# A change to a kernel

A Trainium2 kernel in raw Bass. Each change is traced through the code before it is run; then its result is given, and at the end why.

## The inputs

From the reference program:

~~~python
D_MODEL = 1024
BATCH = 1
SEQ = 256
DEPTH = 2
DN_HEADS = 8
DN_HEAD_DIM = 128
DN_WIDTH = DN_HEADS * DN_HEAD_DIM
DN_CONV = 4
DN_CHUNK = 64
SWA_Q_HEADS = 16
SWA_KV_HEADS = 2
SWA_HEAD_DIM = 64
SWA_GROUP = SWA_Q_HEADS // SWA_KV_HEADS
SWA_WIDTH = SWA_Q_HEADS * SWA_HEAD_DIM
SWA_KV_WIDTH = SWA_KV_HEADS * SWA_HEAD_DIM
WINDOW = 128
SWA_BLOCK = 128
ROPE_THETA = 500000.0
ROPE_DIM = SWA_HEAD_DIM // 4
D_FF = 2816
FFN_CONV = 3
EPS = 1e-6
IN_SIZES = (3 * DN_WIDTH, DN_WIDTH, DN_HEADS, DN_HEADS, SWA_WIDTH, SWA_KV_WIDTH, SWA_KV_WIDTH, D_MODEL, D_MODEL)
IN_TOTAL = 4 * DN_WIDTH + 2 * DN_HEADS + SWA_WIDTH + 2 * SWA_KV_WIDTH + 2 * D_MODEL
ATT_HEADS = 8
ATT_HEAD_DIM = 64
ATT_WIDTH = ATT_HEADS * ATT_HEAD_DIM
IDX_HEADS = 4
IDX_DIM = 64
TOPK_MAX = 256
Q_BLOCK = 128
M_HEADS = 4
M_HEAD_DIM = 128
M_WIDTH = M_HEADS * M_HEAD_DIM
CHUNK = 128
CONV_K = 4
ROPE_THETA_2 = 10000.0
_drawn_inputs = setup_inputs
def setup_inputs(seed=0):
    out = dict(first_inputs(seed))
    for name, value in second_inputs(seed + 1).items():
        if name != "x":
            out[name + "_2"] = value
    return out
def setup_inputs(seed=0):
    import zlib
    import numpy as np
    out = dict(_drawn_inputs(seed))
    spreads = {}
    factors = {'norm_mix': 2.865,
     'dn_norm': 3.683,
     'swa_q_norm': 8.0,
     'swa_k_norm': 8.0,
     'ffn_conv_b': 3.102,
     'ffn1_norm_2': 4.249,
     'mix_norm_2': 2.928,
     'conv_b_2': 25.696,
     'q_norm_2': 8.0,
     'k_norm_2': 8.0,
     'm_norm_2': 6.422,
     'ffn2_norm_2': 6.161}
    for name, (base, spread) in spreads.items():
        noise = np.random.default_rng([zlib.crc32(name.encode()), seed]).standard_normal(out[name].shape)
        drawn = base * np.exp(spread * noise) if base else spread * noise
        out[name] = jnp.asarray(drawn.astype(out[name].dtype))
    for name, factor in factors.items():
        out[name] = (out[name] * factor).astype(out[name].dtype)
    return out
~~~

## The kernel

This version passes the check below. Parts that the changes do not touch are left out, as marked.

~~~python
from contextlib import ExitStack
import numpy as np
import concourse.bass as bass
from concourse import mybir
F32 = mybir.dt.float32
I32 = mybir.dt.int32
F32R = mybir.dt.float32r
ALU = mybir.AluOpType
ACT = mybir.ActivationFunctionType
AXX = mybir.AxisListType.X
P = 128
T = 256
D = 1024
KT = D // P
LAYERS = 2
# ... lines 16 to 24 left out
NS = 3
TOPK = T // 4
# ... lines 27 to 41 stand in the diff
    c[:, C_IDENT:C_IDENT + P] = i == j
    c[:, C_ONES:C_ONES + P] = 1.0
    c[:, C_TRIU:C_TRIU + P] = i <= j
    c[:, C_BLK:C_BLK + P] = (i // 64) == (j // 64)
    for at, half in ((C_PERM1, 8), (C_PERM2, 32)):
        m = np.zeros((P, P), np.float32)
        for base in (0, 64):
            for r in range(half):
                m[base + r + half, base + r] = -1.0
# ... lines 51 to 59 stand in the diff
    c[:, C_SIN2:C_SIN2 + T] = np.sin(ang)
    c[:, C_SWA:C_SWA + P] = np.where(j <= i, 0.0, NEG)
    c[:, C_SWA + P:C_SWA + 2 * P] = np.where(j > i, 0.0, NEG)
    c[:, C_SWA + 2 * P:C_SWA + 3 * P] = np.where(j <= i, 0.0, NEG)
    c[:, C_CAUS:C_CAUS + P] = np.where(j <= i, 0.0, NEG)
    c[:, C_CAUS + 2 * P:C_CAUS + 3 * P] = np.where(j <= i, 0.0, NEG)
    inv1 = (500000.0 ** (-np.arange(8, dtype=np.float32) / np.float32(8))).astype(np.float32)
    lane = np.arange(P) % 64
    c[:, C_COL + COL_EPS] = EPS
    c[:, C_COL + COL_QS] = np.log(128.0 ** -0.5)
# ... lines 70 to 75 stand in the diff
VC = dict(ffn_conv=0, ffn_conv_b=66)
VD = dict(ffn1_norm_2=0, mix_norm_2=8, ffn2_norm_2=16, conv_w_2=24, conv_b_2=56, q_norm_2=64, k_norm_2=65, m_norm_2=66)
# ... lines 78 to 85 left out
SIDE = [(0, 2), (0, 3)] + [(0, i) for i in range(8, 24)] + [(1, i) for i in range(24)]
def side_after(chunks):
    even = lambda chunks_, loads: [i * chunks_ // loads for i in range(loads)]
    at = {}
# ... lines 90 to 128 left out
def build(nc, a, out):
# ... lines 130 to 149 left out
    R = {key: r for r, key in enumerate(k for k in turns if k[0] not in unbanked)}
    with ExitStack() as ctx:
        def sb(name, *shape, dt=F32):
            return ctx.enter_context(nc.sbuf_tensor(name, list(shape), dt))
        bank = [ctx.enter_context(nc.psum_tensor(f"bank{i}", [P, 512], F32)) for i in range(8)]
        L, B = bank[0:2], bank[2:8]
        LV = [b[:, :].rearrange("p (m t) -> p m t", m=2) for b in L]
# ... lines 157 to 162 left out
        ccol = sb("ccol", P, KT)
        modc = sb("modc", P, 48)
        scol = sb("scol", P, 16)
        cosr = sb("cosr", P, T)
        sinr = sb("sinr", P, T)
# ... lines 168 to 183 left out
        acc = sb("acc", P, 2, D)
        acc_at = nc.sbuf_base - 4 * 2 * D
        side = [sb(f"side{i}", P, 2 * D) for i in range(2)]
        def ar(at, *shape):
            n = int(np.prod(shape))
            v = arena[:, at:at + n]
            if len(shape) == 2:
                return v.rearrange("p (a b) -> p a b", a=shape[0])
            if len(shape) == 3:
                return v.rearrange("p (a b c) -> p a b c", a=shape[0], b=shape[1])
            return v
        qkv = ar(0, 24, T)
# ... lines 196 to 201 stand in the diff
        CV, RV = ar(10240, 2, 512), ar(11264, 2, 512)
        T1, TU, TL = ar(16384, 2, 512), ar(17408, 2, 512), ar(18432, 2, 512)
        flat = lambda v: v.rearrange("p a b -> p (a b)")
        RSQ = [flat(gab[:, 2 * j:2 * j + 2, :]) for j in range(4)] + [flat(gbb[:, 4:6, :])]
        rtmp = flat(gbb[:, 6:8, :])
        xin2 = ar(6144, 2, D)
# ... lines 208 to 214 left out
        XV = ar(11264, 2, 512)
# ... lines 216 to 238 left out
        IT = zf[:, 1152:1920].rearrange("p (a b) -> p a b", a=2)
# ... lines 240 to 253 left out
        def k(at, n=P):
            return K[:, at:at + n]
        def col(i):
            return K[:, C_COL + i:C_COL + i + 1]
        ident, ones = k(C_IDENT), k(C_ONES)
        def vc(tile, l, row):
            return vcol[:, VT[tile, l], row:row + 1]
        VT = {(t_, l): (3 * l + t_ if t_ < 3 else 6 + l) for t_ in range(4) for l in range(LAYERS)}
        def bcast(v, n):
# ... lines 263 to 268 stand in the diff
        x_landed = sem("x_landed")
        k_landed = sem("k_landed")
# ... lines 271 to 276 left out
        mod_summed = sem("mod_summed")
        head_sum_done = sem("head_sum_done")
        decay_sums = sem("decay_sums")
# ... lines 280 to 286 stand in the diff
        step_done = sem("step_done")
        osum_done = sem("osum_done")
        rope_sum = sem("rope_sum")
        rope_turned = sem("rope_turned")
# ... lines 291 to 310 left out
        side_landed = [ctx.enter_context(nc.semaphore(f"side_landed{i}")) for i in range(2)]
        side_summed = sem("side_summed")
# ... lines 313 to 335 left out
        d_gcc = sem("d_gcc")
        d_coef = sem("d_coef")
# ... lines 338 to 343 stand in the diff
        rope_added = sem("rope_added")
        rows_masked = sem("rows_masked")
# ... lines 346 to 375 left out
        w_copied = sem("w_copied")
        in_copied = sem("in_copied")
# ... lines 378 to 389 left out
        offdiag_ready = sem("offdiag_ready")
# ... lines 391 to 400 left out
        rope_squared = sem("rope_squared")
        w_landed = [ctx.enter_context(nc.semaphore(f"weights_landed{i}")) for i in range(NS)]
        v_chain, a_chain = vector_order, scalar_order
# ... lines 404 to 410 left out
        def release(key):
            kind, l, i = key
            if kind == "adr":
                return mod_ready, GROUPS.index((l, i)) + 1
            if kind == "qkv":
                return conv_done, 12 * l + i + 1
            if kind == "qk":
                return conv_scaled, 4 * l + i + 1
            if kind in ("aq", "qi"):
                return q_scaled, 3 * l + 2 * (kind == "qi") + i + 1
            if kind == "om":
                return om_scaled, 2 * l + i + 1
            if kind in ("swq", "z", "ga", "gb", "vm"):
                return in_copied, INC[key]
            if kind in ("dno", "swo"):
                return merged, 8 * l + 4 * (kind == "swo") + i + 1
            if kind == "wo":
                return x_done, X0["wo", l] + 2 * i + 2
            if kind == "out":
                return x_done, X0["out", l] + i + 1
            if kind == "ua":
                return fconv_done, FP * l + i + 1
            fi = {"ul": l, "g1": 2 + 2 * l, "u1": 2 + 2 * l, "g2": 3 + 2 * l, "u2": 3 + 2 * l}[kind]
            if kind[0] == "g":
                return gate_scaled, FP * (fi - 2) + i + 1
            return hidden_ready, FP * fi + i + 1
# ... lines 437 to 441 left out
        PLACE, PREV, last_in = {}, {}, {}
        for key in R:
            at = key[2] % 3 if key[0] == "qkv" else R[key] % 2
# ... lines 445 to 447 left out
        rope_bank = [L[1 - R["adr", l, 3] % 2] for l in range(LAYERS)]
# ... lines 449 to 462 left out
        for l in range(LAYERS):
            for tile, rows in ((0, VA), (1, VB), (2, VC), (3, VD)):
                for name, r0 in rows.items():
                    src = a[name][l]
                    if name in ("swa_q_norm", "swa_k_norm", "q_norm_2", "k_norm_2"):
                        src = src.rearrange("(a n) -> a n", a=1)
# ... lines 469 to 471 left out
                    if name == "conv_w_2":
                        src = src.rearrange("k a (j p) -> (k a j) p", p=P)
                    elif name == "m_norm_2":
                        pass
                    elif len(src.shape) == 2:
                        src = src.rearrange("k (j p) -> (k j) p", p=P)
# ... lines 478 to 480 left out
        for at, name, n in ((R_ALOG, "dn_a_log", 16), (R_DTB, "dn_dt_bias", 16), (R_SINK, "swa_sinks", 32), (R_GB, "gate_b_2", 16)):
# ... lines 482 to 486 left out
        KV_AHEAD = ((0,), (1, 2), (3,), ())
# ... lines 488 to 571 left out
        def _(pe):
# ... lines 573 to 676 left out
            def rope_turn_late(l, j):
                n = 5 * l + j
                pe.wait_ge(rope_normed, n + 1)
                if j:
                    pe.wait_ge(rope_added, n)
                else:
                    pe.wait_ge(rope_factor, 5 * l + 5)
                src = swq[:, 2 * j:2 * j + 2, :] if j < 4 else kd[:, :, :]
                mm(rope_bank[l][:, :], k(C_PERM1), src, start=True, stop=True).then_inc(rope_turned, 1)
                cnt["rn"] += 1
                cnt["rp"] += 1
# ... lines 688 to 715 left out
            def weigh(hh, n, store, v_of):
                banks = store[4]
                pe.wait_ge(probs_copied, n + 1)
                pair, nb = cnt["pv"] // 2, len(banks)
# ... lines 720 to 801 left out
            def last_down(kc, l, fi, summed):
                wh, wl = down_start(kc, l, FP - 1, fi)
                for u in range(4):
# ... lines 805 to 811 left out
                    if summed is not None and u >= 2:
                        sum_pair(summed, u - 2)
                if summed is not None:
                    sum_pair(summed, 2)
                    sum_pair(summed, 3)
# ... lines 817 to 842 stand in the diff
                    at = 2 * (c % 4) + m
                    for t in range(KT):
                        last = mm(L[r % 2][:, at:at + 1], w[:, t, m * P:(m + 1) * P], ccol[:, t:t + 1], start=(t == 0), stop=(t == KT - 1))
# ... lines 846 to 850 left out
            def reduce_start(g, made):
                r = R["adr", 0, g]
                for c in made:
                    for m in range(2):
                        at = 2 * (c % 4) + m
                        last = mm(L[r % 2][:, at:at + 1], acc[:, g, at * P:(at + 1) * P], ones[:, 0:1], start=True, stop=True)
                last.then_inc(mod_summed, 1)
            pe.wait_ge(c_landed, 48)
            tr(L[1][:, 0:KT], crow[0:KT, :], ident[0:KT, 0:KT]).then_inc(c_turned, 1)
# ... lines 860 to 870 left out
            for j in range(2):
                pe.wait_ge(side_landed[j], 16)
# ... lines 873 to 879 left out
            mm(B[2][:, T:2 * T], ones[0:1, :], posf[0:1, :], start=True, stop=True).then_inc(start_transposed, 1)
# ... lines 881 to 883 left out
            for l in range(LAYERS):
# ... lines 885 to 891 left out
                for i in range(4):
# ... lines 893 to 895 left out
                    for n in (8 * l + 2 * i, 8 * l + 2 * i + 1):
# ... lines 897 to 899 left out
                        mm(B[n % 2][:, :], ones, HSQ[:, n % 8, :], start=True, stop=True).then_inc(head_sum_done, 1)
                if l == 0:
                    pe.wait_ge(k_landed, 16)
# ... lines 903 to 909 stand in the diff
                for g in range(4):
# ... lines 911 to 917 stand in the diff
                    for j in range(4):
                        mm(B[b + 1][:, j * P:(j + 1) * P], qkv[:, 8 + h0 + j, tk], qkv[:, h0 + j, tk], start=True, stop=True)
                    for j in range(4):
# ... lines 921 to 936 stand in the diff
                        tr(for_k[:, j * P:(j + 1) * P], qkv[:, 8 + h0 + j, tk], ident)
# ... lines 938 to 997 stand in the diff
                    for j in range(4):
                        last = mm(B[hh][:, j * P:(j + 1) * P], Y[:, hh, j, :], VX[:, hh, j, :], start=True, stop=True)
                    last.then_inc(step_done, 1)
                for hh in range(2):
                    pe.wait_ge(y_updated, last_level + 3 + hh)
# ... lines 1003 to 1020 left out
                pe.wait_ge(rope_added, 5 * l + 5)
# ... lines 1022 to 1044 left out
            for l in range(LAYERS):
# ... lines 1046 to 1075 left out
                def index(hh):
                    if hh >= 2:
                        pe.wait_ge(index_read, 4 * l + hh - 1)
                    b, lo = B[hh % 2], 64 * (hh % 2)
                    kk = kd[lo:lo + 64, 1, :]
                    mm(b[:, 0:P], swq[lo:lo + 64, 4 + hh // 2, 0:P], kk[:, 0:P], start=True, stop=True)
                    mm(b[:, P:3 * P], swq[lo:lo + 64, 4 + hh // 2, P:T], kk, start=True, stop=True).then_inc(index_done, 1)
# ... lines 1083 to 1139 left out
        def _(dve):
            v = nc.vector
            count = [0]
            def then(*ins):
                for i in ins:
                    i.then_inc(v_chain, 1)
                count[0] += len(ins)
                dve.wait_ge(v_chain, count[0])
# ... lines 1148 to 1177 left out
                v.tensor_tensor(cols, L[R["adr", l, g] % 2][:, 0:KT], vcol[:, va, KT * g:KT * g + KT], ALU.add).then_inc(mod_ready, 1)
# ... lines 1179 to 1313 left out
            def attention_gated(l, last_copies):
# ... lines 1315 to 1322 left out
                def out_low(i):
                    dve.wait_ge(out_rounded, 4 * l + i + 1)
                    pair = slice(2 * i, 2 * i + 2)
# ... lines 1326 to 1407 left out
            for l in range(LAYERS):
# ... lines 1409 to 1429 left out
                v.tensor_tensor(sm2(0, 8), sm2(3, 8), over(nea[:, 8 * l:8 * l + 8], 2), ALU.mult).then_inc(d_glog, 1)
# ... lines 1431 to 1439 left out
                rope_piece = lambda j: swq[:, 2 * j:2 * j + 2, :] if j < 4 else kd[:, :, :]
                halves_of = lambda ap: ap.rearrange("p (m t) -> p m t", m=2)
                def rope_norm(j):
                    dve.wait_ge(rope_factor, 5 * l + j + 1)
# ... lines 1444 to 1458 stand in the diff
                f4 = lambda ap: ap.rearrange("p (a b) -> p a b", a=4)
                def exponents(g):
# ... lines 1461 to 1471 left out
                    v.tensor_tensor(tl, over(k(C_ML), 4), t1, ALU.subtract).then_inc(d_exponent, 1)
                def rows(g):
# ... lines 1474 to 1476 left out
                    then(v.tensor_tensor(QM[:, g, :, :], f4(B[b + 1][:, :]), f4(TU[:, g % 2, :]), ALU.mult),
                         v.tensor_tensor(LL[:, g, :, :], f4(B[b + 2][:, :]), bcast(beta[:, c, h0:h0 + 4], P), ALU.mult))
                    if c == 1:
# ... lines 1480 to 1505 stand in the diff
                    dve.wait_ge(kv_transposed, 4 * l + g + 1)
# ... lines 1507 to 1522 stand in the diff
                    for n in range(first, past):
                        dst, b = places[n]
                        dve.wait_ge(step_done, 12 * l + n + 1)
                        v.tensor_copy(dst, f4(B[b][:, :])).then_inc(step_copied, 1)
# ... lines 1527 to 1530 left out
                def split_merge(i):
                    dve.wait_ge(merge_rounded, 4 * l + i + 1)
                    pair = slice(2 * i, 2 * i + 2)
                    v.tensor_tensor(h_low[:, pair, :], mrg[:, pair, :], h_high[:, pair, :].bitcast(F32), ALU.subtract).then_inc(merge_split, 1)
                for i in range(4):
# ... lines 1536 to 1539 left out
                    v.tensor_tensor(mrg[:, 2 * i:2 * i + 2, :], LV[R[key] % 2], gab[:, 2 * i:2 * i + 2, :], ALU.mult).then_inc(merged, 1)
                for i in range(4):
# ... lines 1542 to 1547 left out
                    v.tensor_tensor(mrg[:, 2 * i:2 * i + 2, :], mrg[:, 2 * i:2 * i + 2, :], y2, ALU.add).then_inc(merged, 1)
# ... lines 1549 to 1551 left out
                for i in range(4):
# ... lines 1553 to 1555 left out
                    for m in range(2):
                        t = 2 * i + m
                        v.scalar_tensor_tensor(out=x[:, t, :], in0=LV[R[key] % 2][:, m, :], scalar=modc[:, 16 + t:17 + t],
                                                   in1=x[:, t, :], op0=ALU.mult, op1=ALU.add).then_inc(x_done, 1)
# ... lines 1560 to 1592 left out
            for l in range(LAYERS):
# ... lines 1594 to 1640 left out
                def index(hh):
                    dve.wait_ge(index_read, 4 * l + hh + 1)
                    ins = []
                    for c, cols in ((0, slice(0, P)), (1, slice(P, 3 * P))):
                        src, w = IT[:, hh % 2, cols], wi[:, c, hh:hh + 1]
                        if hh:
                            ins.append(v.scalar_tensor_tensor(out=IX[:, cols], in0=src, scalar=w, in1=IX[:, cols], op0=ALU.mult, op1=ALU.add))
                        else:
                            ins.append(v.tensor_scalar(IX[:, cols], src, w, None, ALU.mult))
                    then(ins[0])
                    ins[1].then_inc(index_added, 1)
                    dve.wait_ge(index_added, 4 * l + hh + 1)
# ... lines 1653 to 1735 left out
        def _(act):
            a_ = nc.scalar.activation
            count = [0]
            def then(*ins):
                for i in ins:
                    i.then_inc(a_chain, 1)
                count[0] += len(ins)
                act.wait_ge(a_chain, count[0])
# ... lines 1744 to 1830 left out
            def round_pair(store):
                high, banks = store[2], store[4]
                pair = pairs[0]
# ... lines 1834 to 1890 left out
            for l in range(LAYERS):
# ... lines 1892 to 1910 left out
                a_(kd[:, :, :], B[2][:, :].rearrange("p (g t) -> p g t", g=2), ACT.Copy).then_inc(in_copied, 1)
                vb = VT[1, l]
                for i in range(13):
# ... lines 1914 to 1916 left out
                    if l == 0 and i == 0:
                        act.wait_ge(start_v, 3)
                        then(a_(sinr[:, :], ta, ACT.Sin))
                        a_(cosr[:, :], tc_, ACT.Sin, bias=col(COL_HPI), scale=-1.0).then_inc(start_a, 1)
                    if i >= 1:
                        silu_of_conv(12 * l + i - 1, qkv[:, 2 * i - 2:2 * i, :])
                for i in range(4):
                    split(SI["z", l, i] + 2)
                    act.wait_ge(chunk_multiplied, M["z", l, i] + 1)
                    a_(zbuf[:, 2 * i:2 * i + 2, :], LV[R["z", l, i] % 2], ACT.Silu).then_inc(in_copied, 1)
                nc.scalar.preload_act_table_set("natural_log_exp_and_others")
                for i in range(4):
                    split(min(SI["swq", l, i] + 2, SI["swq", l, 3] + 1))
                    act.wait_ge(chunk_multiplied, M["swq", l, i] + 1)
                    a_(swq[:, 2 * i:2 * i + 2, :], LV[R["swq", l, i] % 2], ACT.Copy).then_inc(in_copied, 1)
# ... lines 1932 to 1938 left out
                for g in range(4):
# ... lines 1940 to 1943 left out
                        kcs = sm(8, 8)[:, 4 * g:4 * g + 4]
                        then(a_(kcs, kcs, ACT.Exp))
                    else:
                        then(a_(QD[:, g - 2, :, :], B[3 * (g % 2)][:, :].rearrange("p (a b) -> p a b", a=4), ACT.Exp))
                    a_(tl, tl, ACT.Exp).then_inc(d_exp, 1)
                    for j in range(g, g + 1 + (g == 3)):
# ... lines 1950 to 1970 stand in the diff
                        for j in (2 * (i % 2), 2 * (i % 2) + 1):
                            a_(b[:, 2 * j:2 * j + 2, :], b[:, 2 * j:2 * j + 2, :], ACT.Sigmoid).then_inc(gates_ready, 1)
                    split(SI["dno", l, i] + 2)
                for i in range(4):
                    split(SI["swo", l, i] + 2)
                    act.wait_ge(merged, 8 * l + 4 + i + 1)
                    a_(h_high[:, 2 * i:2 * i + 2, :], mrg[:, 2 * i:2 * i + 2, :], ACT.Copy).then_inc(merge_rounded, 1)
# ... lines 1978 to 1990 left out
            for l in range(LAYERS):
# ... lines 1992 to 2018 left out
                def values_out(i):
                    key = ("vm", l, i)
                    split(SI[key] + 3)
                    src = LV[R[key] % 2].rearrange("p c (h e) -> p c h e", h=2)
# ... lines 2023 to 2088 left out
        def _(pool):
            g_ = nc.gpsimd
            def rope_squares(pieces, squares):
                for j, src, ready, n in pieces:
                    pool.wait_ge(ready, n)
                    g_.tensor_tensor(squares[j].rearrange("p (m t) -> p m t", m=2), src, src, ALU.mult).then_inc(rope_squared, 1)
            pooled = [0]
            def then(*ins):
                for i in ins:
                    i.then_inc(pool_order, 1)
                pooled[0] += len(ins)
                pool.wait_ge(pool_order, pooled[0])
            def side_sum(j):
                n = GROUPS.index((SIDE[j][0], SIDE[j][1] // 4))
                pool.wait_ge(side_landed[j % 2], 16 * (j // 2 + 1))
                if n >= 2:
                    pool.wait_ge(mod_summed, n - 1)
# ... lines 2106 to 2110 left out
                g_.tensor_tensor(acc[:, n % 2, c0:c0 + 256], w[:, 0, :], w[:, 1, :], ALU.add).then_inc(side_summed, 1)
            pool.wait_ge(c_ready, 1)
            pool.wait_ge(k_landed, 16)
            for l in range(LAYERS):
                for i in range(8):
# ... lines 2116 to 2122 left out
                    g_.tensor_tensor(HSQ[:, i, :].rearrange("p (m t) -> p m t", m=2), qq, qq, ALU.mult).then_inc(head_squared, 1)
                for n in range(8 * l, 8 * l + 8):
                    i = n % 8
                    pool.wait_ge(head_factor, n + 1)
# ... lines 2127 to 2141 stand in the diff
                    g_.tensor_tensor(OSQ[:, i, :].rearrange("p (m t) -> p m t", m=2), o, o, ALU.mult).then_inc(out_squared, 1)
                pool.wait_ge(mod_summed, 6 * l + 4)
# ... lines 2144 to 2166 left out
~~~

## The check

Each version is built for the chip and then run in the instruction-level simulator with its race detector on. The run must end, and the outputs must be finite and agree with the reference within bounds. A version can fail by a data race, a semaphore race, a deadlock, NaN or inf, wrong values, a read of memory that it has not written, or a refusal by the build. The simulator fills memory that was never written with NaN and refuses most reads of bytes that still belong to an earlier tile. The race detector takes semaphore waits and drains, with what follows from them, as order. Queue order serves between TensorE's matmuls and transposes, except in the row-tile case below; on another engine it does not order a compute instruction's write after an earlier compute instruction's read, whatever the distance. It also counts as data races, when nothing orders them, two engines on one PSUM bank and 32-partition quadrant, reads included; two matmuls from different row tiles of one tiling mode into one bank and quadrant; and two Pool instructions in which different Q7 cores both read or both write the same 16 partitions, the cores being counted from each operand's start partition. A wait on an engine's compute instruction covers its earlier compute instructions. Most reads of SBUF or PSUM bytes last written under another tensor's name are refused, padding included.

## Change 1, to the kernel above

~~~diff
--- before.py
+++ after.py
@@ -27,15 +27,16 @@
 C_IDENT, C_ONES, C_TRIU, C_BLK, C_PERM1, C_PERM2 = (i * P for i in range(6))
 C_MU = 6 * P
 C_LV = 7 * P
-LEVELS = 7
-C_COS2 = C_LV + LEVELS * P
+BLOCK = 16
+LEVELS = (4, 5)
+C_COS2 = C_LV + len(LEVELS) * P
 C_SIN2 = C_COS2 + T
 C_CAUS = C_SIN2 + T
 C_SWA = C_CAUS + 2 * P
 C_ML = C_CAUS
 C_COL = C_SWA + 3 * P
-COL_EPS, COL_QS, COL_INV, COL_HPI, COL_ONE, COL_KS = range(6)
-C_ALL = C_COL + 8
+COL_EPS, COL_QS, COL_INV, COL_HPI, COL_ONE, COL_KS, COL_LOW, COL_HIGH, COL_MLOW, COL_MHIGH = range(10)
+C_ALL = C_COL + 10
 def shape_constants():
     c = np.zeros((P, C_ALL), np.float32)
     i, j = np.arange(P)[:, None], np.arange(P)[None, :]
@@ -51,9 +52,9 @@
                 m[base + r, base + r + half] = 1.0
         c[:, at:at + P] = m
     c[:, C_MU:C_MU + P] = np.where(j >= i, 0.0, NEG)
-    for s in range(LEVELS):
+    for n, s in enumerate(LEVELS):
         w = 1 << s
-        c[:, C_LV + s * P:C_LV + (s + 1) * P] = (i // (2 * w) == j // (2 * w)) & (i // w % 2 == 1) & (j // w % 2 == 0)
+        c[:, C_LV + n * P:C_LV + (n + 1) * P] = (i // (2 * w) == j // (2 * w)) & (i // w % 2 == 1) & (j // w % 2 == 0)
     inv2 = (10000.0 ** (-np.arange(32, dtype=np.float32) / np.float32(32))).astype(np.float32)
     ang = (np.arange(T, dtype=np.float32)[None, :] * inv2[np.arange(P) % 32][:, None]).astype(np.float32)
     c[:, C_COS2:C_COS2 + T] = np.cos(ang)
@@ -70,6 +71,9 @@
     c[:, C_COL + COL_INV] = np.where(lane < 16, inv1[lane % 8], 0.0)
     c[:, C_COL + COL_HPI] = np.pi / 2
     c[:, C_COL + COL_ONE] = 1.0
+    second = (np.arange(P) % 32 >= BLOCK).astype(np.float32)
+    c[:, C_COL + COL_LOW], c[:, C_COL + COL_HIGH] = 1.0 - second, second
+    c[:, C_COL + COL_MLOW], c[:, C_COL + COL_MHIGH] = second - 1.0, -second
     return c
 VA = dict(b_ada=0, norm_mix=48, norm_ffn=56, dn_norm=64, swa_q_norm=65, swa_k_norm=66)
 VB = dict(dn_conv=0)
@@ -196,6 +200,9 @@
         QM, LL, LO = ar(6144, 4, 4, P), ar(8192, 4, 4, P), ar(10240, 4, 4, P)
         Y, YT, W = ar(12288, 4, 4, P), ar(14336, 4, 4, P), ar(16384, 4, 4, P)
         KX, VX = ar(18432, 4, 4, P), ar(20480, 4, 4, P)
+        gathered, turned_blocks = ar(20480, 512), ar(20992, 512)
+        inverse, product = ar(21504, BLOCK, BLOCK), ar(21760, 256)
+        spread, spread_turned = ar(22016, 512), ar(22528, 512)
         QD = gbb[:, 0:4, :].rearrange("p (g a) (c t) -> p g (a c) t", g=2, c=2)
         U, S1, WT, oT = ar(8192, 4, 4, P), ar(14336, 2, 4, P), ar(16384, 2, 4, P), ar(10240, HD, T)
         OSQ = ar(12288, 4, 512)
@@ -263,6 +270,14 @@
             return v.unsqueeze(2).to_broadcast([P, v.shape[1], n])
         def over(v, n):
             return v.unsqueeze(1).to_broadcast([P, n, v.shape[1]])
+        def block_rows(g, q):
+            rows_of = slice(32 * q, 32 * q + 32)
+            to = gathered[rows_of, :].rearrange("p (c s m) -> p s c m", c=BLOCK, s=2)[:, :, :, 4 * g:4 * g + 4]
+            return to, LL[rows_of, g, :, rows_of].rearrange("p j (s c) -> p s c j", s=2)
+        def block_place(q):
+            rows_of = slice(32 * q, 32 * q + 32)
+            to = Y.rearrange("p g j t -> p (g j) t")[rows_of, :, rows_of].rearrange("p m (s r) -> p m s r", s=2)
+            return to, spread_turned[rows_of, :].rearrange("p (r s m) -> p m s r", r=BLOCK, s=2)
         def sem(name):
             return ctx.enter_context(nc.semaphore(name))
         inputs_landed = sem("inputs_landed")
@@ -280,7 +295,6 @@
         prep_done = sem("prep_done")
         winv_done = sem("winv_done")
         yinv_done = sem("yinv_done")
-        yt_first = sem("yt_first")
         yt_turned = sem("yt_turned")
         yt_copied = sem("yt_copied")
         kv_transposed = sem("kv_transposed")
@@ -338,6 +352,10 @@
         d_exponent = sem("d_exponent")
         d_rows = sem("d_rows")
         y_updated = sem("y_updated")
+        y_zeroed = sem("y_zeroed")
+        blocks_gathered = sem("blocks_gathered")
+        blocks_inverted = sem("blocks_inverted")
+        mod_copied = sem("mod_copied")
         kv_ready = sem("kv_ready")
         step_copied = sem("step_copied")
         rope_normed = sem("rope_normed")
@@ -817,26 +835,26 @@
             def mod_reduce(l, g):
                 n = GROUPS.index((l, g))
                 pe.wait_ge(side_summed, 4 * n - 2)
-                if PREV["adr", l, g] is not None:
+                if g == 3:
+                    pe.wait_ge(mod_copied, 2 * l + 2)
+                elif PREV["adr", l, g] is not None:
                     pe.wait_ge(*release(PREV["adr", l, g]))
                 for m in range(KT):
                     last = mm(L[R["adr", l, g] % 2][:, m:m + 1], acc[:, n % 2, m * P:(m + 1) * P], ones[:, 0:1], start=True, stop=True)
                 last.then_inc(mod_summed, 1)
-            def mod_whole(l, c):
-                j, g = SIDE.index((l, c)), c // 4
-                r = R["adr", l, g]
-                if c % 4 == 0:
-                    pe.wait_ge(*release(PREV["adr", l, g]))
-                pe.wait_ge(side_landed[j % 2], 16 * (j // 2 + 1))
-                w = side[j % 2][:, :].rearrange("p (t n) -> p t n", t=KT)
-                for m in range(2):
-                    at = 2 * (c % 4) + m
+            def mod_pair(l, pair):
+                r = R["adr", l, 3]
+                if pair == 0:
+                    pe.wait_ge(*release(PREV["adr", l, 3]))
+                else:
+                    pe.wait_ge(mod_copied, 2 * l + 1)
+                for half in range(2):
+                    j = SIDE.index((l, 12 + 2 * pair + half))
+                    pe.wait_ge(side_landed[j % 2], 16 * (j // 2 + 1))
+                    w = side[j % 2][:, :].rearrange("p (t n) -> p t n", t=KT)
                     for t in range(KT):
-                        last = mm(L[r % 2][:, at:at + 1], w[:, t, m * P:(m + 1) * P], ccol[:, t:t + 1], start=(t == 0), stop=(t == KT - 1))
-                last.then_inc(side_summed, 1)
-                if c % 4 == 3:
-                    pe.wait_ge(side_summed, j + 1)
-                    mm(L[r % 2][:, KT:KT + 1], ident, ones[:, 0:1], start=True, stop=True).then_inc(mod_summed, 1)
+                        last = mm(L[r % 2][:, half * T:(half + 1) * T], ccol[:, t:t + 1].to_broadcast([P, P]), w[:, t, :], start=(t == 0), stop=(t == KT - 1))
+                    last.then_inc(side_summed, 1)
             def weigh_start(c, w, used):
                 r = R["adr", 0, c // 4]
                 for m in range(2):
@@ -903,7 +921,6 @@
                 pe.wait_ge(d_glog, l + 1)
                 glog = sm2(0, 8)
                 mm(B[5][:, 0:16], k(C_TRIU), sm(0), start=True, stop=True).then_inc(decay_sums, 1)
-                mod_whole(l, 12)
                 pe.wait_ge(head_normed, 8 * l + 8)
                 pe.wait_ge(silu_done, 12 * l + 12)
                 pe.wait_ge(d_gcc, l + 1)
@@ -911,7 +928,6 @@
                     c, h0, b = g // 2, 4 * (g % 2), 3 * (g % 2)
                     tk = slice(c * P, c * P + P)
                     if g >= 2:
-                        mod_whole(l, 11 + g)
                         pe.wait_ge(d_rows, 4 * l + g - 1)
                     for j in range(4):
                         mm(B[b][:, j * P:(j + 1) * P], glog[:, c, h0 + j:h0 + j + 1].to_broadcast([P, P]), k(C_TRIU), start=True, stop=True)
@@ -921,16 +937,17 @@
                         last = mm(B[b + 2][:, j * P:(j + 1) * P], qkv[:, 8 + h0 + j, tk], qkv[:, 8 + h0 + j, tk], start=True, stop=True)
                     last.then_inc(prep_done, 1)
                     rope_sum_late(l, g)
-                mod_whole(l, 15)
                 rope_sum_late(l, 4)
+                mod_pair(l, 0)
+                mod_pair(l, 1)
                 def kv_turn(g):
                     c, h0 = g // 2, 4 * (g % 2)
                     tk = slice(c * P, c * P + P)
                     for_k, for_v = (B[3], B[5]) if g % 2 == 0 else (B[0], B[1])
                     if g == 0:
-                        pe.wait_ge(yt_copied, 4 * (LEVELS - 2) * (l + 1))
+                        pe.wait_ge(yt_copied, 12 * (l + 1))
                     if g == 1:
-                        pe.wait_ge(w_copied, 4 * (LEVELS - 1) * (l + 1))
+                        pe.wait_ge(w_copied, 12 * (l + 1))
                     if g >= 2:
                         pe.wait_ge(kv_ready, 4 * l + g - 1)
                     for j in range(4):
@@ -938,60 +955,70 @@
                     for j in range(4):
                         last = tr(for_v[:, j * P:(j + 1) * P], qkv[:, 16 + h0 + j, tk], ident)
                     last.then_inc(kv_transposed, 1)
-                def turned_back(s, g):
-                    tn = 4 * ((LEVELS - 2) * l + s - 1) + g
-                    pe.wait_ge(y_updated, 4 * (LEVELS * l + s) + g + 1)
-                    if s > 1 or g >= 2:
-                        pe.wait_ge(yt_copied, tn - 1)
+                def turned_back(k_, g):
+                    n = 12 * l + 4 * k_ + g
+                    pe.wait_ge(y_updated, 16 * l + 4 + (4 * (k_ - 1) + g + 1 if k_ else 0))
+                    if k_ or g >= 2:
+                        pe.wait_ge(yt_copied, n - 1)
                     for j in range(4):
-                        last = tr(B[3 + 2 * (g % 2)][:, j * P:(j + 1) * P], Y[:, g, j, :], ident)
+                        b_ = B[3 + 2 * (g % 2)]
+                        if k_ < 2:
+                            last = tr(b_[:, j * P:(j + 1) * P], Y[:, g, j, :], ident)
+                        else:
+                            last = tr(b_[0:64, j * 64:(j + 1) * 64], Y[0:64, g, j, 0:64], ident[0:64, 0:64])
                     last.then_inc(yt_turned, 1)
-                for s in range(LEVELS):
+                def offdiag_times(k_, g):
+                    n = 12 * l + 4 * k_ + g
+                    if k_ < 2:
+                        pe.wait_ge(offdiag_ready, 8 * l + 4 * k_ + g + 1)
+                    pe.wait_ge(y_updated, 16 * l + 4 + (4 * (k_ - 1) + g + 1 if k_ else 0))
+                    if k_ or g >= 2:
+                        pe.wait_ge(w_copied, n - 1)
+                    for j in range(4):
+                        if k_ < 2:
+                            last = mm(B[g % 2][:, j * P:(j + 1) * P], LO[:, g, j, :], Y[:, g, j, :], start=True, stop=True)
+                        else:
+                            last = mm(B[g % 2][0:64, j * 64:(j + 1) * 64], LL[64:P, g, j, 0:64], Y[64:P, g, j, 64:P], start=True, stop=True)
+                    last.then_inc(winv_done, 1)
+                def inverse_times(k_, g):
+                    n = 12 * l + 4 * k_ + g
+                    pe.wait_ge(w_copied, n + 1)
+                    pe.wait_ge(yt_copied, n + 1)
+                    if k_ or g >= 2:
+                        pe.wait_ge(y_updated, 16 * l + 4 + 4 * k_ + g - 1)
+                    for j in range(4):
+                        b_ = B[2 + 2 * (g % 2)]
+                        if k_ < 2:
+                            last = mm(b_[:, j * P:(j + 1) * P], YT[:, g, j, :], W[:, g, j, :], start=True, stop=True)
+                        else:
+                            last = mm(b_[0:64, j * 64:(j + 1) * 64], YT[0:64, g, j, 0:64], W[0:64, g, j, 0:64], start=True, stop=True)
+                    last.then_inc(yinv_done, 1)
+                turned_back(0, 0)
+                turned_back(0, 1)
+                offdiag_times(0, 0)
+                offdiag_times(0, 1)
+                for g in (2, 3):
+                    turned_back(0, g)
+                    offdiag_times(0, g)
+                for k_ in range(3):
+                    if k_:
+                        for g in range(4):
+                            offdiag_times(k_, g)
+                            if g == 0:
+                                turned_back(k_, 3)
+                    else:
+                        mod_reduce(l, 3)
+                    rope_turn_late(l, 2 * k_)
                     for g in range(4):
-                        n = 4 * (LEVELS * l + s) + g
-                        wn = 4 * ((LEVELS - 1) * l + s - 1) + g
-                        pe.wait_ge(offdiag_ready, n + 1)
-                        if s == 0 and g >= 2:
-                            pe.wait_ge(y_updated, n - 1)
-                        if s == 0 and g < 2:
-                            pe.wait_ge(d_rows, 4 * l + 3)
-                        if s == 1:
-                            pe.wait_ge(y_updated, 4 * LEVELS * l + min(g + 3, 4))
-                        if s > 1:
-                            pe.wait_ge(y_updated, n - 3)
-                        if s > 1 or (s == 1 and g >= 2):
-                            pe.wait_ge(w_copied, wn - 1)
-                        for j in range(4):
-                            if s == 0:
-                                last = tr(B[g % 2][:, j * P:(j + 1) * P], LO[:, g, j, :], ident)
-                            else:
-                                last = mm(B[g % 2][:, j * P:(j + 1) * P], LO[:, g, j, :], Y[:, g, j, :], start=True, stop=True)
-                        last.then_inc(winv_done, 1)
-                        if s >= 2 and g == 0:
-                            turned_back(s - 1, 3)
-                    if s >= 2:
-                        rope_turn_late(l, s - 2)
-                    for g in range(4):
-                        if s == 0:
-                            continue
-                        n = 4 * (LEVELS * l + s) + g
-                        wn = 4 * ((LEVELS - 1) * l + s - 1) + g
-                        for other in KV_AHEAD[g] if s == LEVELS - 1 else ():
+                        for other in KV_AHEAD[g] if k_ == 2 else ():
                             kv_turn(other)
-                        pe.wait_ge(w_copied, wn + 1)
-                        if s == 1:
-                            pe.wait_ge(yt_first, 4 * l + g + 1)
-                        if s > 1:
-                            pe.wait_ge(yt_copied, 4 * ((LEVELS - 2) * l + s - 2) + g + 1)
-                        if s > 1 or g >= 2:
-                            pe.wait_ge(y_updated, n - 1)
-                        for j in range(4):
-                            last = mm(B[2 + 2 * (g % 2)][:, j * P:(j + 1) * P], YT[:, g, j, :], W[:, g, j, :], start=True, stop=True)
-                        last.then_inc(yinv_done, 1)
-                        if s < LEVELS - 1 and g >= 1:
-                            turned_back(s, g - 1)
+                        inverse_times(k_, g)
+                        if k_ < 2 and g >= 1:
+                            turned_back(k_ + 1, g - 1)
+                        if k_ < 2 and g == 2:
+                            rope_turn_late(l, 2 * k_ + 1)
                 pe.wait_ge(kv_ready, 4 * l + 4)
-                last_level = 4 * (LEVELS * (l + 1) - 1)
+                last_level = 16 * l + 12
                 base = 12 * l
                 for hh in range(2):
                     pe.wait_ge(y_updated, last_level + hh + 1)
@@ -1444,15 +1471,13 @@
                     w = vc(0, l, VA["swa_q_norm"] if j < 4 else VA["swa_k_norm"])
                     v.scalar_tensor_tensor(out=rope_piece(j), in0=rope_piece(j), scalar=w, in1=halves_of(RSQ[j]),
                                            op0=ALU.mult, op1=ALU.mult).then_inc(rope_normed, 1)
-                def rope_mix(j, g):
-                    if g == 1:
-                        dve.wait_ge(rope_turned, 5 * l + j + 1)
-                        then(v.tensor_tensor(halves_of(rtmp), halves_of(rope_bank[l][:, :]), over(sinr[:, :], 2), ALU.mult))
-                    if g == 2:
-                        then(v.tensor_tensor(rope_piece(j), rope_piece(j), over(cosr[:, :], 2), ALU.mult))
-                    if g == 3:
-                        v.tensor_tensor(rope_piece(j), rope_piece(j), halves_of(rtmp), ALU.add).then_inc(rope_added, 1)
-                        dve.wait_ge(rope_added, 5 * l + j + 1)
+                def rope_turned_in(j):
+                    dve.wait_ge(rope_turned, 5 * l + j + 1)
+                    then(v.tensor_tensor(halves_of(rtmp), halves_of(rope_bank[l][:, :]), over(sinr[:, :], 2), ALU.mult))
+                    then(v.tensor_tensor(rope_piece(j), rope_piece(j), over(cosr[:, :], 2), ALU.mult))
+                def rope_added_in(j):
+                    v.tensor_tensor(rope_piece(j), rope_piece(j), halves_of(rtmp), ALU.add).then_inc(rope_added, 1)
+                    dve.wait_ge(rope_added, 5 * l + j + 1)
                 turned[0] += 5
                 factored[0] += 5
                 gcc, beta, nbe, kc = sm2(5, 8), sm2(4, 8), sm2(7, 8), sm(8, 8)
@@ -1480,26 +1505,41 @@
                         qd = QD[:, g - 2, :, :]
                         then(v.tensor_tensor(qd, qd, qkv[:, h0:h0 + 4, P:T], ALU.mult))
                     v.tensor_tensor(LL[:, g, :, :], LL[:, g, :, :], f4(TL[:, g % 2, :]), ALU.mult).then_inc(d_rows, 1)
-                def first_turned(g):
-                    dve.wait_ge(offdiag_ready, 4 * LEVELS * l + g + 1)
-                    v.tensor_tensor(YT[:, g, :, :], over(ident, 4), LO[:, g, :, :], ALU.subtract).then_inc(yt_first, 1)
-                def first_level(g):
-                    dve.wait_ge(winv_done, 4 * LEVELS * l + g + 1)
-                    v.tensor_tensor(Y[:, g, :, :], over(ident, 4), f4(B[g % 2][:, :]), ALU.subtract).then_inc(y_updated, 1)
+                def gather_last():
+                    dve.wait_ge(d_rows, 4 * l + 4)
+                    then(*[v.tensor_copy(*block_rows(3, q)) for q in range(4)])
+                def invert_blocks():
+                    dve.wait_ge(blocks_gathered, 3 * l + 3)
+                    then(v.transpose(turned_blocks, gathered))
+                    ct = turned_blocks.rearrange("p (c h r) -> p c h r", c=BLOCK, h=2)
+                    then(v.tensor_scalar(inverse, ct[:, :, 1, :], col(COL_MHIGH), None, ALU.mult))
+                    then(v.scalar_tensor_tensor(out=inverse, in0=ct[:, :, 0, :], scalar=col(COL_MLOW), in1=inverse, op0=ALU.mult, op1=ALU.add))
+                    v.memset(ar(21504, BLOCK * BLOCK)[:, 0:BLOCK * BLOCK:BLOCK + 1], 1.0).then_inc(v_chain, 1)
+                    count[0] += 1
+                    for j in range(1, BLOCK - 1):
+                        n = BLOCK - 1 - j
+                        part = product.rearrange("p (c r) -> p c r", c=BLOCK)[:, 0:j, 0:n]
+                        row = inverse[:, j, j + 1:BLOCK].unsqueeze(1).to_broadcast([P, j, n])
+                        then(v.tensor_tensor(part, row, inverse[:, 0:j, j].unsqueeze(2).to_broadcast([P, j, n]), ALU.mult))
+                        then(v.tensor_tensor(inverse[:, 0:j, j + 1:BLOCK], inverse[:, 0:j, j + 1:BLOCK], part, ALU.add))
+                    wide_rows = spread.rearrange("p (r h c) -> p r h c", r=BLOCK, h=2)
+                    by_row = inverse.rearrange("p c r -> p r c")
+                    then(v.tensor_scalar(wide_rows[:, :, 0, :], by_row, col(COL_LOW), None, ALU.mult),
+                         v.tensor_scalar(wide_rows[:, :, 1, :], by_row, col(COL_HIGH), None, ALU.mult))
+                    v.transpose(spread_turned, spread).then_inc(blocks_inverted, 1)
+                    dve.wait_ge(blocks_inverted, l + 1)
+                    dve.wait_ge(y_zeroed, l + 1)
+                    for q in range(2):
+                        v.tensor_copy(*block_place(q)).then_inc(y_updated, 1)
                 for g in range(5):
                     if g < 4:
                         exponents(g)
                     if g >= 1:
                         rows(g - 1)
-                    if g == 2:
-                        first_turned(0)
-                        first_turned(1)
-                first_turned(2)
-                first_level(0)
-                first_level(1)
-                first_turned(3)
-                first_level(2)
-                first_level(3)
+                gather_last()
+                invert_blocks()
+                rope_norm(0)
+                rope_norm(1)
                 def scaled_kv(g):
                     c, h0 = g // 2, 4 * (g % 2)
                     for_k, for_v = (B[3], B[5]) if g % 2 == 0 else (B[0], B[1])
@@ -1507,16 +1547,26 @@
                     kcf = kc[:, h0:h0 + 4] if c == 0 else nbe[:, 1, h0:h0 + 4]
                     then(v.tensor_tensor(KX[:, g, :, :], f4(for_k[:, :]), bcast(kcf, P), ALU.mult))
                     v.tensor_tensor(VX[:, g, :, :], f4(for_v[:, :]), bcast(beta[:, c, h0:h0 + 4], P), ALU.mult).then_inc(kv_ready, 1)
-                for s in range(1, LEVELS):
+                for k_ in range(3):
                     for g in range(4):
-                        for other in KV_AHEAD[g] if s == LEVELS - 1 else ():
+                        for other in KV_AHEAD[g] if k_ == 2 else ():
                             scaled_kv(other)
-                        dve.wait_ge(yinv_done, 4 * ((LEVELS - 1) * l + s - 1) + g + 1)
-                        v.tensor_tensor(Y[:, g, :, :], Y[:, g, :, :], f4(B[2 + 2 * (g % 2)][:, :]), ALU.subtract).then_inc(y_updated, 1)
-                        if s >= 2:
-                            rope_mix(s - 2, g)
-                        if s < LEVELS - 1 and g == 3:
-                            rope_norm(s - 1)
+                        dve.wait_ge(yinv_done, 12 * l + 4 * k_ + g + 1)
+                        if k_ < 2:
+                            v.tensor_tensor(Y[:, g, :, :], Y[:, g, :, :], f4(B[2 + 2 * (g % 2)][:, :]), ALU.subtract).then_inc(y_updated, 1)
+                        else:
+                            v.tensor_tensor(Y[0:64, g, :, 64:P], Y[0:64, g, :, 64:P], f4(B[2 + 2 * (g % 2)][0:64, 0:256]), ALU.subtract).then_inc(y_updated, 1)
+                        if g == 0:
+                            rope_turned_in(2 * k_)
+                        if g == 1:
+                            rope_added_in(2 * k_)
+                            if k_ < 2:
+                                rope_norm(2 * k_ + 2 + k_ % 2 * 0)
+                        if g == 2 and k_ < 2:
+                            rope_norm(2 * k_ + 3) if k_ == 0 else None
+                        if g == 3 and k_ < 2:
+                            rope_turned_in(2 * k_ + 1)
+                            rope_added_in(2 * k_ + 1)
                 places = [(U[:, 0], 0), (U[:, 1], 1), (WT[:, 0], 2), (WT[:, 1], 3), (S1[:, 0], 4), (S1[:, 1], 5), (oT[:, 0:4, 0:P], 0),
                           (oT[:, 4:8, 0:P], 1), (U[:, 2], 2), (U[:, 3], 3), (oT[:, 0:4, P:T], 4), (oT[:, 4:8, P:T], 5)]
                 def copy_steps(first, past):
@@ -1950,21 +2000,47 @@
                         act.wait_ge(rope_sum, 5 * l + j + 1)
                         rsqrt(RSQ[j], rope_bank[l][:, :], 1.0 / 64, 0.0, rope_factor)
                         sums[0] += 1
-                def copy_back(s, g):
-                    act.wait_ge(yt_turned, 4 * ((LEVELS - 2) * l + s - 1) + g + 1)
-                    a_(YT[:, g, :, :], B[3 + 2 * (g % 2)][:, :].rearrange("p (a b) -> p a b", a=4), ACT.Copy).then_inc(yt_copied, 1)
-                for s in range(1, LEVELS):
-                    for g in range(4):
-                        n = 4 * (LEVELS * l + s) + g
-                        act.wait_ge(winv_done, n + 1)
-                        if s >= 2:
-                            act.wait_ge(yinv_done, 4 * ((LEVELS - 1) * l + s - 1) + g - 3)
+                def copy_mod(pair):
+                    act.wait_ge(side_summed, 24 * l + 8 + 2 * pair)
+                    a_(acc[:, 1, 512 * pair:512 * pair + 512], L[R["adr", l, 3] % 2][:, :], ACT.Copy, scale=1.0 / P).then_inc(mod_copied, 1)
+                def copy_back(k_, g):
+                    act.wait_ge(yt_turned, 12 * l + 4 * k_ + g + 1)
+                    src = B[3 + 2 * (g % 2)]
+                    if k_ < 2:
+                        a_(YT[:, g, :, :], src[:, :].rearrange("p (a b) -> p a b", a=4), ACT.Copy).then_inc(yt_copied, 1)
+                    else:
+                        a_(YT[0:64, g, :, 0:64], src[0:64, 0:256].rearrange("p (a b) -> p a b", a=4), ACT.Copy).then_inc(yt_copied, 1)
+                def copy_w(k_, g):
+                    act.wait_ge(winv_done, 12 * l + 4 * k_ + g + 1)
+                    if k_:
+                        act.wait_ge(yinv_done, 12 * l + 4 * (k_ - 1) + g + 1)
+                    if k_ < 2:
                         a_(W[:, g, :, :], B[g % 2][:, :].rearrange("p (a b) -> p a b", a=4), ACT.Copy).then_inc(w_copied, 1)
-                        if s >= 2 and g == 0:
-                            copy_back(s - 1, 3)
-                    for g in range(3):
-                        if s < LEVELS - 1:
-                            copy_back(s, g)
+                    else:
+                        a_(W[0:64, g, :, 0:64], B[g % 2][0:64, 0:256].rearrange("p (a b) -> p a b", a=4), ACT.Copy).then_inc(w_copied, 1)
+                copy_mod(0)
+                act.wait_ge(blocks_inverted, l + 1)
+                act.wait_ge(y_zeroed, l + 1)
+                for q in (2, 3):
+                    to, of = block_place(q)
+                    a_(to, of, ACT.Copy).then_inc(y_updated, 1)
+                copy_back(0, 0)
+                copy_back(0, 1)
+                copy_w(0, 0)
+                copy_w(0, 1)
+                for g in (2, 3):
+                    copy_back(0, g)
+                    copy_w(0, g)
+                copy_mod(1)
+                for k_ in range(3):
+                    if k_:
+                        for g in range(4):
+                            copy_w(k_, g)
+                            if g == 0:
+                                copy_back(k_, 3)
+                    if k_ < 2:
+                        for g in range(3):
+                            copy_back(k_ + 1, g)
                 attention_gated(l)
                 for i in range(4):
                     for b in (gab, gbb)[i // 2:i // 2 + 1]:
@@ -2127,15 +2203,19 @@
                     qq = qkv[:, 2 * i:2 * i + 2, :]
                     g_.tensor_tensor(qq, qq, RV[:, n % 2, :].rearrange("p (m t) -> p m t", m=2), ALU.mult).then_inc(head_normed, 1)
                 rope_squares([(j, swq[:, 2 * j:2 * j + 2, :], in_copied, INC["swq", l, j]) for j in range(4)] + [(4, kd[:, :, :], in_copied, INC["s1", l, 0])], RSQ)
-                for s in range(LEVELS):
+                g_.memset(Y[:, :, :, :], 0.0).then_inc(y_zeroed, 1)
+                for g in range(3):
+                    pool.wait_ge(d_rows, 4 * l + g + 1)
+                    for q in range(4):
+                        ins = g_.tensor_copy(*block_rows(g, q))
+                    ins.then_inc(blocks_gathered, 1)
+                for k_ in range(len(LEVELS)):
                     for g in range(4):
-                        if s == 0:
+                        if k_ == 0:
                             pool.wait_ge(d_rows, 4 * l + g + 1)
                         else:
-                            pool.wait_ge(winv_done, 4 * (LEVELS * l + s - 1) + g + 1)
-                        if s == 1:
-                            pool.wait_ge(yt_first, 4 * l + g + 1)
-                        g_.tensor_tensor(LO[:, g, :, :], LL[:, g, :, :], over(k(C_LV + s * P), 4), ALU.mult).then_inc(offdiag_ready, 1)
+                            pool.wait_ge(winv_done, 12 * l + g + 1)
+                        g_.tensor_tensor(LO[:, g, :, :], LL[:, g, :, :], over(k(C_LV + k_ * P), 4), ALU.mult).then_inc(offdiag_ready, 1)
                 pool.wait_ge(step_copied, 12 * l + 12)
                 for i in range(4):
                     o = oT[:, 2 * i:2 * i + 2, :]
~~~

### Trace

1. Hunks in order.
- Constants: `LEVELS = (4, 5)`, two level masks, four new columns, `C_ALL = C_COL + 10`.
- Arena views: `gathered` 20480, `turned_blocks` 20992, `inverse` 21504, `product` 21760, `spread` 22016, `spread_turned` 22528 (512 long). All but the last lie in `VX` (20480..22527).
- Helpers `block_rows`, `block_place`.
- Semaphores: `yt_first` removed; `y_zeroed`, `blocks_gathered`, `blocks_inverted`, `mod_copied` added.
- PE: `mod_whole` becomes `mod_pair`; `mod_reduce(l, 3)` waits on `mod_copied`; three levels `k_` with `turned_back`, `offdiag_times`, `inverse_times` on B0..B5.
- DVE: `rope_mix` split; `gather_last`, `invert_blocks`; new `rope_norm` placement.
- ACT: `copy_mod` into `acc[:, 1]`, block copies into `Y`, `copy_back`, `copy_w`.
- Pool: memset of `Y`, gathers of `LL`, two `LO` levels.

2. Rope counts, l = 0. PE calls `rope_turn_late(l, 2 * k_)` for j = 0, 2, 4 and `rope_turn_late(l, 2 * k_ + 1)` for j = 1, 3; each waits `rope_normed >= j + 1`. DVE calls `rope_norm(0)`, `rope_norm(1)`, then at k_=0: g=1 gives `rope_norm(2)`, g=2 gives `rope_norm(3)`. At k_=1, g=1: `2 * 1 + 2 + 1 % 2 * 0` = 4, as `1 % 2 * 0` is 0; g=2 gives `None`. Five norms, in order 0..4. PE turn 4 (k_=2) needs norm 4, issued at k_=1. PE turn 1 (k_=0, after g=2) needs `rope_added >= 1`, given at DVE g=1. The sums come to 5 per layer.

3. `y_updated`: DVE 2 block copies, ACT 2, then 12 updates, 16 per layer. Two engines increment it, but the lowest wait is `16 * l + 4`, and the fifth increment follows `yinv_done`, which follows that wait. Only the four copies can meet it. `yt_copied`, `w_copied`, `winv_done`, `yinv_done` each count 12 per layer, agreeing with `12 * (l + 1)`. `last_level = 16 * l + 12` plus `hh + 1` names the k_=2 updates.

4. Deadlock question on PE/ACT. ACT order: cb(0,0), cb(0,1), cw(0,0), cw(0,1), cb(0,2), cw(0,2), cb(0,3), cw(0,3), `copy_mod(1)`, cb(1,0..2), cw(1,0), cb(1,3). `turned_back(0,2)`: n=2, waits `yt_copied >= 1`, bank B3 freed by cb(0,0). `turned_back(1,3)`: n=7, waits 6 = cb(1,1), bank B5. `mod_reduce(l, 3)` waits `mod_copied >= 2`; `copy_mod(1)` needs only earlier PE work. `mod_pair(l, 1)` waits `mod_copied >= 1`, issued before the block copies. `inverse_times(1,0)` waits `y_updated >= 7`, the update (0,2) reading B2. No cycle appears. `side_summed`: j for chunk 12 at l=0 is 6, so pair 0 ends at 8 and pair 1 at 10, matching `24 * l + 8 + 2 * pair`.

5. Bank sharing. `rope_bank[l]` is the other L bank from `L[R["adr", l, 3] % 2]`, so `copy_mod` and the rope accesses are apart. `mod_reduce` writes its bank after `mod_copied >= 2l+2`. The first `turned_back` and `offdiag_times` write B3, B5, B0, B1 after `y_updated >= 4`, which follows the DVE `rows(3)` reads through `gather_last` (`d_rows >= 4`) and, for ACT's exponent reads, ACT's earlier position before its block copies.

6. `acc[:, 1]` write by `copy_mod(0)`. GROUPS for SIDE: (0,0),(0,2),(0,3) with (0,1) somewhere in left-out lines; `mod_reduce` reads `acc[:, n % 2]`, and Pool waits `mod_summed >= 6l+4`, so group 3 is n = 6l+3, slot 1, as written. The earlier reader of slot 1 is a PE instruction issued before `mod_pair`, covered by the wait on `side_summed`. The next Pool writer waits on `mod_summed`. Row broadcast times `1/P`, summed over 128 partitions against `ones`, gives the column. This closes.

7. `invert_blocks`, neighbours on DVE. `then(v.scalar_tensor_tensor(out=inverse...))` is waited. The memset of the diagonal increments `v_chain`, `count[0] += 1`, and no wait follows. The next instruction, j=1, n=14, reads `inverse[:, 1, 2:16]` and `inverse[:, 0:1, 1]`. Flat offsets c*16+r: 18..31 and 1. The memset writes 0, 17, 34, ...: disjoint by element, but 17 lies inside the span 1..31 only if spans are joined; each operand alone is 18..31 or 1, and neither holds a diagonal offset. Its `then` waits count+1, which includes the memset. At j=2 the read `inverse[:, 0:2, 2]` is offsets 2, 18; the diagonal is never read in the loop, correctly: `inverse[c=j, r>j]` already holds −L[r,j]. The recurrence X[r,c] += (−L[r,j])·X[j,c] for c<j uses row `inverse[:, j, j+1:]`, column j, which is first modified at steps j' > j, so it still holds −L. Values are right.

8. Pool memset of `Y` (12288..14335). `g_.memset(Y...)` has no wait of its own; it follows `rope_squares`, whose waits are `in_copied`, and the `head_factor` waits. Question: who used these bytes last? `RV = ar(11264, 2, 512)` ends at 12287, so the `head_normed` reads do not touch `Y`. `OSQ = ar(12288, 4, 512)` belongs to the previous layer, written by Pool and ACT and read by PE and DVE long before later `in_copied` increments. `HSQ` is defined on left-out lines 208 to 238; its 8 × 512 elements are written by Pool and read by PE (`head_sum_done`); Pool waits `head_factor >= 8l+8`, which follows all those sums. Covered if it overlaps.

9. Pool gathers. `block_rows(g, q)` reads `LL[rows_of, ...]` and writes `gathered[rows_of]`, both starting at partition 32q. The check counts cores from each operand's start partition, and flags two Pool instructions where different Q7 cores both read or both write the same 16 partitions. For `gathered`: q fixed, different g, same start, same core. For `LL`: the gather at q=1 reads partitions 32..47 with core 0; the following `g_.tensor_tensor(LO[:, g], LL[:, g], ...)` starts at partition 0, so partitions 32..47 are read by core 2, same bytes `LL[32:64, g, :, 32:64]`. Between them: the waits `d_rows` (DVE increments) only. `blocks_gathered` is incremented but Pool never waits on it, and no `then` is used. `d_rows >= 4` does not follow the gathers, since `rows(3)` precedes the DVE wait on `blocks_gathered`. The Trainium skill, GPSIMD Engine Reference, states consecutive Pool instructions are no barrier between cores. If the rule goes by partitions rather than bytes, the memset (core 2 writing 32..47) against the q=1 gather write conflicts even earlier, also without a wait. A race by the check's rule, on every schedule.

10. Remaining places. `gathered` is written by Pool (g 0..2) and DVE (g=3) on interleaved, disjoint columns. At k_=2, `offdiag_times` uses row tile 64 into B0/B1, and `inverse_times` and `turned_back` row tile 0 into B2..B5; `kv_turn(1)` writes B0/B1 only after `w_copied >= 12`. `VX` is rewritten after the inversion on DVE, behind `blocks_inverted`. `spread_turned` reaches 23039; the arena size is on left-out lines. The multi-dim access patterns have three free dims; DVE transposes are 32×32 blockwise on [128, 512], as the layout intends.

11. Weighing. Counts, banks and values close. The certain fault is step 9: Pool gathers starting at partitions 32, 64, 96 and the full-height Pool `LO` product read the same `LL` partitions from different cores with no Pool wait between. The forecast is a data race, met in layer 0; a build refusal over arena space cannot be judged from the printed lines.

Verdict before the run: it fails with a data race (chance of passing: 25 in 100).

### Result

The version failed with a data race.

~~~text
RaceCondition: Serialization hazard (Pool instruction with Q7 core 2 reading SBUF partitions 32-47 then Pool instruction with Q7 core 0 reading SBUF partitions 32-47): the earlier instruction is Pool instruction #46 and engine Pool is only synchronized with Pool instructions through #42 when the current instruction issues; two Q7 cores both reading, or both writing, the same 16 SBUF partitions at the same time can corrupt data and hang the Pool engine (seen on trn2 hardware). Make the Pool engine wait for the earlier instruction's completion before it issues the current one.
Earlier instruction:
I-24901 :  PL TensorTensor wait:S[in_copied]>=1 out=[dt.float32@gbb_set+1024:[[2048, 128], [1, 512]]] in=[dt.float32@kd_set:[[512, 128], [1, 512]], dt.float32@kd_set:[[512, 128], [1, 512]]] op=AluOpType.mult  update:S[rope_squared]++1
Current instruction:
I-24905 :  PL TensorCopy out=[dt.float32@arena_set+774144:[[23552, 32], [16, 2], [32, 16], [1, 4]]] in=[dt.float32@arena_set+761888:[[23552, 32], [1, 32], [128, 4]]] 
~~~

## Trying a fix

Step 9 of the trace found this fault. Core 2 reading 32-47 is #46, the full-height `rope_squares` product of `kd`; core 0 is the `block_rows(g, q)` copy at q = 1. The missing Pool waits on either side of the gathers are the cause.

~~~diff
--- before.py
+++ after.py
@@ -2205,4 +2205,5 @@
                 rope_squares([(j, swq[:, 2 * j:2 * j + 2, :], in_copied, INC["swq", l, j]) for j in range(4)] + [(4, kd[:, :, :], in_copied, INC["s1", l, 0])], RSQ)
                 g_.memset(Y[:, :, :, :], 0.0).then_inc(y_zeroed, 1)
+                pool.wait_ge(y_zeroed, l + 1)
                 for g in range(3):
                     pool.wait_ge(d_rows, 4 * l + g + 1)
@@ -2210,4 +2211,5 @@
                         ins = g_.tensor_copy(*block_rows(g, q))
                     ins.then_inc(blocks_gathered, 1)
+                pool.wait_ge(blocks_gathered, 3 * l + 3)
                 for k_ in range(len(LEVELS)):
                     for g in range(4):
~~~

The first wait completes the squares and the memset before any copy starts at partition 32q; the second completes all twelve copies before the full-height `LO` products. Among the gathers each partition group keeps one core. Both semaphores are raised by Pool alone, one and three times a layer, and both waits follow their increments, so no cycle arises. Faults hidden so far remain possible: the unwaited diagonal memset, the arena's earlier users, or the new block values. Chance of passing: 72 in 100.

The patched version passed the check.

The run confirms that with the two waits the reported pair is gone and no second fault appears; the patched version was not run on a chip. Only the first wait lies between the reported pair. The second is owed to the same rule for the gathers and the `LO` products, a pair that no message reports. They cure it by making the earlier instructions complete, and each gives up an overlap between full-height Pool work and the gathers. Neither hunk was tested alone. "Step 9 of the trace found this fault" is too broad: that step named the `LO` product and the memset against the gathers, and found the missing waits, but did not name the `kd` square.

## Why change 1 failed

The rule comes from the check: two Pool instructions that nothing orders may not both read, or both write, the same 16 partitions from different cores, whatever the tensors. Before the change, the printed Pool operands in this stretch all started at partition 0, so each core kept its own partitions and this rule asked for no wait there. The message reports the harm as seen on trn2 hardware.

The trace in hindsight. The forecast was right. Step 9 decided it, blaming the right lines but not the reported pair: it tested the gather against the `LO` product and the memset, and not against the earlier `kd` square. Its doubt "by partitions rather than bytes" is settled for partitions, since the two reads reported are of different tensors. Step 10's doubt over arena space is settled too: 23039 fits a row of 23552, and the patched version was built. Steps 6 (`GROUPS`) and 8 (`HSQ` placement) rested on left-out lines; the passing run reported no fault there.

To carry over. When a change adds a Pool instruction whose operand starts at another partition than the operands of the Pool instructions around it, compare it with each of those, before and after, that nothing orders with it, on any tensor. The check goes by core and 16-partition group, and sets reads against reads and writes against writes.
